# A change to a kernel

A Trainium2 kernel in raw Bass. Each change is traced through the code before it is run; then its result is given, and at the end why.

## The inputs

From the reference program:

~~~python
D_MODEL = 1024
BATCH = 1
SEQ = 512
DEPTH = 2
DEC_BATCH = 8
DEC_SEQ = 8
PAST_LEN = 256
PAGE_SIZE = 128
POOL_WIDTH = D_MODEL // 4
POOL_WINDOWS = (2, 4, 8, 16)
POOL_GROUP_W = POOL_WIDTH // len(POOL_WINDOWS)
POOL_KEEP = max(POOL_WINDOWS) - 1
GMLP_WIDTH = D_MODEL // 4
GMLP_GROUPS = 4
GMLP_GROUP_W = GMLP_WIDTH // GMLP_GROUPS
CHUNK = 128
N_HEADS = 8
HEAD_DIM = 64
N_KV_HEADS = 2
GQA = N_HEADS // N_KV_HEADS
NSA_WIDTH = N_HEADS * HEAD_DIM
ROT_DIM = HEAD_DIM // 4
ROPE_THETA = 500000.0
CMP_LEN = 32
CMP_STRIDE = 16
CMP_HIDDEN = 2 * HEAD_DIM
SEL_LEN = 64
SEL_TOPN = 16
WINDOW = 512
Q_BLOCK = 128
N_EXPERTS = 16
N_EXPERT_GROUPS = 4
EXPERTS_PER_GROUP = N_EXPERTS // N_EXPERT_GROUPS
TOP_K = 2
D_EXPERT = D_MODEL // 4
DN_ALPHA = (2 * DEPTH) ** 0.25
DN_BETA = (8 * DEPTH) ** -0.25
LN_EPS = 1e-5
NEG_INF = -1e30
FORCE = 1e9
IN_SPLITS = (POOL_WIDTH, GMLP_WIDTH, GMLP_WIDTH, NSA_WIDTH, 6 * N_KV_HEADS * HEAD_DIM, 3 * N_HEADS, 3 * D_MODEL)
~~~

The reference program's inputs, by name, type and shape:

~~~text
x_prompt: float32 [1, 512, 1024]
x_sample: float32 [8, 8, 1024]
cache_cmp_kv: float32 [2, 20, 128, 2, 2, 64]
cache_sel_kv: float32 [2, 20, 128, 2, 2, 64]
state_win_kv: float32 [2, 8, 256, 2, 2, 64]
state_pool: float32 [2, 8, 15, 256]
page_table: int32 [8, 2]
w_in: float32 [2, 1024, 5144]
pool_w: float32 [2, 4, 64, 64]
pool_scale: float32 [2, 256]
gmlp_ln_g: float32 [2, 256]
gmlp_ln_b: float32 [2, 256]
gmlp_ws: float32 [2, 4, 128, 128]
gmlp_bs: float32 [2, 4, 128]
cmp_pe: float32 [2, 2, 32, 64]
cmp_w1: float32 [2, 2, 2048, 128]
cmp_b1: float32 [2, 2, 128]
cmp_w2: float32 [2, 2, 128, 64]
w_branch_pool: float32 [2, 256, 1024]
w_branch_gmlp: float32 [2, 256, 1024]
w_branch_nsa: float32 [2, 512, 1024]
w_out: float32 [2, 1024, 1024]
ln1_g: float32 [2, 1024]
ln1_b: float32 [2, 1024]
ln2_g: float32 [2, 1024]
ln2_b: float32 [2, 1024]
w_router: float32 [1024, 16]
b_router: float32 [16]
w_gate: float32 [2, 16, 1024, 256]
w_up: float32 [2, 16, 1024, 256]
w_down: float32 [2, 16, 256, 1024]
~~~

## The kernel

This version passes the check below. Parts that the changes do not touch are left out, as marked.

~~~python
from contextlib import ExitStack
import numpy as np
import concourse.bass as bass
from concourse import mybir
F32 = mybir.dt.float32
F32R = mybir.dt.float32r
I32 = mybir.dt.int32
BF16 = mybir.dt.bfloat16
ALU = mybir.AluOpType
ACT = mybir.ActivationFunctionType
AX = mybir.AxisListType
D, SEQ, L = 1024, 512, 2
B, TS, PAST, PAGE = 8, 8, 256, 128
NS = B * TS
TOK = SEQ + NS
KT_D = D // 128
NT = SEQ // 128
TILES = [128] * NT + [NS]
NTT = len(TILES)
WIN = (2, 4, 8, 16)
KEEP = 15
HD, NH, NKV, GQA = 64, 8, 2, 4
CL, CS = 32, 16
# ... lines 24 to 30 left out
NCH = 4
CW = TM // NCH
# ... lines 33 to 38 left out
MAXCH = 24
# ... lines 40 to 45 left out
               ("chunk", 32), ("gm", 128), ("gms", 64), ("blk", 4), ("rowhead", 4), ("mhalf", NTT), ("gsel", 256), ("lane", 128), ("row1", 1), ("tile128", 2 * NTT),
# ... lines 47 to 57 left out
def constants():
# ... lines 59 to 87 left out
    for w in WIN:
# ... lines 89 to 92 left out
        sb, sr = np.arange(B * KEEP) // KEEP, np.arange(B * KEEP) % KEEP - KEEP
# ... lines 94 to 107 left out
    put("chunk", np.tile(np.arange(32), (128, 1)))
# ... lines 109 to 117 left out
    spare = np.concatenate([np.zeros(MAXCH + 2), TOK + np.arange(MAXCH + 2)])
# ... lines 119 to 122 left out
    for g in range(2):
        for p in range(128):
            gs[(4 * g + p // 32) * 8 + p % 8, g, p] = 1
# ... lines 126 to 131 stand in the diff
    def after(self, ins):
        self.n += 1
        ins.then_inc(self.sem, 1)
        self.eng.wait_ge(self.sem, self.n)
LAYER_NAME = [""]
def sbuf(nc, name, shape, dt):
    return nc.sbuf_tensor(name + LAYER_NAME[0], shape, dt)
def two_types(nc, ctx, name, shape):
    with sbuf(nc, name + "_low", shape, F32R) as low:
        pass
    return ctx.enter_context(sbuf(nc, name, shape, F32)), low
class Ctx:
    pass
def build(nc, io):
    with ExitStack() as ctx:
        k = Ctx()
        k.nc, k.io = nc, io
        LAYER_NAME[0] = ""
        def sb(name, shape, dt=F32):
            return ctx.enter_context(sbuf(nc, name, shape, dt))
        k.sems = []
        k.by_name = {}
        def sem(name):
            if name not in k.by_name:
                k.by_name[name] = ctx.enter_context(nc.semaphore(name))
# ... lines 157 to 159 left out
        k.const = sb("const", [128, NCONST])
        k.c = {n: k.const[:, lo:hi] for n, (lo, hi) in _C.items()}
        k.x = sb("x", [128, NTT, D])
        k.xT, k.xT_low = two_types(nc, ctx, "xT", [128, KT_D, TOK])
        k.oT, k.oT_low = two_types(nc, ctx, "oT", [128, KT_D, TOK])
        k.pt = sb("page_ids", [1, B * PAST // PAGE], I32)
        k.mk = sb("mask16", [128, 6 * 128], BF16)
        k.rk = sb("count16", [128, 2, 128], BF16)
        k.wr = sb("w_router", [128, KT_D, E])
        k.br = sb("b_router", [128, E])
        k.ps = ctx.enter_context(nc.psum_tensor("ps", [128, 8, 512], F32))
        k.ident = k.c["ident"]
        k.pt_in, k.router_in, k.x_in = sem("page_ids_in"), sem("router_in"), sem("x_in")
# ... lines 173 to 178 stand in the diff
            LAYER_NAME[0] = f"_{l + 1}" if l else ""
            k.dve, k.act, k.pool = Steps(nc.vector, dve_s), Steps(nc.scalar, act_s), Steps(nc.gpsimd, pool_s)
            with ExitStack() as phase:
                def sp(name, shape, dt=F32):
                    return phase.enter_context(sbuf(nc, name, shape, dt))
# ... lines 184 to 197 left out
            with ExitStack() as weights:
                k.gu, k.guL = two_types(nc, weights, "gate_up", [128, RING_E, 4096])
                k.dw = weights.enter_context(sbuf(nc, "down", [128, RING_E, 2048], F32))
            k.guH = [t[:, :, :].rearrange("p a t -> p (a t)")[:, 0:4096] for t in (k.oT_low, k.xT_low)]
            k.gu_in = [sem(f"gate_up_in{n}") for n in range(RING_E)]
            k.dw_in = [sem(f"down_in{n}") for n in range(RING_E)]
            k.w_hi, k.w_lo = sem("gate_up_high"), sem("gate_up_low")
# ... lines 205 to 207 left out
            assert sorted(nums) == list(range(min(nums), max(nums) + 1))
            nc.gpsimd.dma_reset(range(min(nums), max(nums) + 1))
            nc.all_engine_barrier(sems_to_clear=range(min(nums), max(nums) + 1))
def first_weights(k, sp, l, u):
    sp.dma_start(k.z_ring[:, u, :].rearrange("p (k n) -> p k n", k=2), k.io["wtm"][l, 0, :, 2 * u:2 * u + 2, :]
                 ).then_inc(k.first_w[u], 16)
# ... lines 214 to 220 stand in the diff
    pages_in, const_in, pages_sorted = sem("cmp_pages_in"), sem("constants_in"), sem("cmp_pages_sorted")
    pe_in = sem("cmp_pe_in")
    unit_done, z_done, z_out = sem("z_unit_done"), sem("z_done"), sem("z_out")
# ... lines 224 to 242 left out
    with ExitStack() as ctx:
        st = ctx.enter_context(sbuf(nc, "v_stats", [128, NTT, 6], F32))
        mv = ctx.enter_context(sbuf(nc, "v_mv", [128, NTT, 2], F32))
        rs = ctx.enter_context(sbuf(nc, "v_rstd", [128, NTT], F32))
        bias = ctx.enter_context(sbuf(nc, "cmp_bias", [128, 4], F32))
        gt = ctx.enter_context(sbuf(nc, "gate_tmp", [128, 2, NKV, 3, 4], F32))
        mx = ctx.enter_context(sbuf(nc, "row_max", [128, 3, NKV], F32))
        den = ctx.enter_context(sbuf(nc, "den", [128, 3, NKV], F32))
        rden = ctx.enter_context(sbuf(nc, "den_inverse", [128, 3, NKV], F32))
        mxc = ctx.enter_context(sbuf(nc, "cmp_max", [128, NT, NH], F32))
        wc = ctx.enter_context(sbuf(nc, "cmp_weight", [128, NT, NH], F32))
        xh = k.oT_low
        with ExitStack() as early:
            def se(name, shape, dt=F32):
                return early.enter_context(sbuf(nc, name, shape, dt))
# ... lines 258 to 261 left out
            pe_rows = se("pe_rows", [128, 2, CL // 2])
            pages = [k.qT[:, :, :].rearrange("p i s -> p (i s)").rearrange("p (h v t) -> p h v t", h=NKV, v=2),
                     se("cmp_pages_b", [128, NKV, 2, 512])[:, :, :, :]]
# ... lines 265 to 273 stand in the diff
            u1 = se("u1", [128, 4, UW])
        dT = k.oT[:, 0:2, :]
        spare = k.oT[:, 4:8, :].rearrange("p a t -> p (a t)")
        bx, bt, hid = (spare[:, n * 4 * NB:(n + 1) * 4 * NB].rearrange("p (n m) -> p n m", n=4) for n in range(3))
        hrep = spare[:, 12 * NB:12 * NB + NKV * 4 * 32].rearrange("p (h i c) -> p h i c", h=NKV, i=4)
        with ExitStack() as late:
            def sl(name, shape, dt=F32):
                return late.enter_context(sbuf(nc, name, shape, dt))
            P = sl("probs", [128, 3, NKV, 512])
# ... lines 283 to 288 left out
        block = ctx.enter_context(nc.Block())
        CHUNKS = (0, 1, 2, "u", 3)
        BANKS = [4 if n == "u" else NTT for n in CHUNKS]
        FIRST = [sum(BANKS[:n]) for n in range(len(CHUNKS) + 1)]
        NRES = FIRST[-1]
        NU = 4 * len(CHUNKS)
        TH = TOK // 2
        width = [512 if CHUNKS[u // 4] == "u" else 2 * CW for u in range(NU)]
# ... lines 297 to 308 left out
        def numbered(without):
            return {n: m for m, n in enumerate(n for n in range(NA) if units[n][0] not in without)}
# ... lines 311 to 314 left out
        first_of = [min(n for n in probs_of if group[n] == gr) for gr in range(len(GROUPS))]
        def columns(n):
            kind, t, i, br = units[n]
# ... lines 318 to 335 stand in the diff
                        sp.dma_start(k.xT[:, ks, :], io["x0T"][:, ks, :]).then_inc(k.x0_in[u], 16)
                        first_weights(k, sp, 0, u)
                    if l == 0 and u == RING - 1:
# ... lines 339 to 349 stand in the diff
                    sp.dma_start(pe_rows[:, :, :], io["peT"][l]).then_inc(pe_in, 16)
                    sp.dma_start(k.small[:, :], io["small"][l]).then_inc(small_in, 16)
                    sp.dma_start(spool[0:B * KEEP, :], io["state_pool2"][l]).then_inc(small_in, 16)
# ... lines 353 to 359 stand in the diff
            sp.wait_ge(roped, 2)
            for n, (op, os) in enumerate([("o_cmp_p", "o_cmp_s"), ("o_sel_p", "o_sel_s"), ("o_win_p", None)]):
                cols = slice(KV0 + 256 * n, KV0 + 256 * (n + 1))
                sp.dma_start(io[op][l].rearrange("(i p) c -> p i c", p=128), k.z[:, 0:NT, cols]).then_inc(k.stored, 16)
                if os:
                    sp.dma_start(io[os][l], k.z[0:NS, NT, cols]).then_inc(k.stored, 16)
                else:
                    for b in range(B):
                        sp.dma_start(io["o_win_s"][l, b, PAST - TS:PAST, :],
                                       k.z[b * TS:(b + 1) * TS, NT, cols]).then_inc(k.stored, 16)
            sp.wait_ge(z_out, NRES)
# ... lines 371 to 380 left out
            for j in range(NPAGES):
                page = sp.value_load(k.pt[0:1, j:j + 1], min_val=0, max_val=N_POOL - 1)
# ... lines 383 to 387 left out
        def _(pool):
            pool.memset(k.z[64:128, NT, :], 0.0).then_inc(z_cleared, 1)
# ... lines 390 to 396 stand in the diff
                at = j % 8 * PAGE // 2
                pool.dma_start(pages[j // 8][:, :, :, at:at + PAGE // 2], io["cmp_pages"][l, page]).then_inc(pages_in, 16)
            pool.wait_ge(const_in, 16)
            for q in range(4):
                unit_ended(pool, NU - 4 + q)
                ks = slice(2 * q, 2 * q + 2)
                pool.tensor_tensor(k.xT[:, ks, :], k.xT_low[:, ks, :].bitcast(F32),
# ... lines 404 to 407 left out
        def project_tensor(pe):
            def product(out, w, x, first, last):
# ... lines 410 to 418 stand in the diff
                    res = FIRST[chunk] + r
                    if q == 0 and res >= 8:
                        pe.wait_ge(z_out, res - 7)
                    for a in range(2):
                        kk = 2 * q + a
# ... lines 424 to 429 stand in the diff
                            at = a * 256 + m * 128
                            last = product(ps[:, res % 8, 0:TH], w(slice(at, at + 128)), x(slice(half * TH, (half + 1) * TH)),
                                           kk == 0, kk == KT_D - 1)
                        else:
                            rows = TILES[r]
                            last = product(ps[0:rows, res % 8, 0:CW], x(slice(r * 128, r * 128 + rows)),
                                           w(slice(a * CW, (a + 1) * CW)), kk == 0, kk == KT_D - 1)
                    if q == 3:
                        last.then_inc(z_done, 1)
                if q < 3:
                    last.then_inc(unit_done, 1)
        def mix_tensor(pe):
# ... lines 442 to 459 left out
            for u in range(4):
                src = k.z[0:NS, NT, Q0 + u * 128:Q0 + (u + 1) * 128]
# ... lines 462 to 530 left out
        def attend_tensor(pe):
# ... lines 532 to 574 left out
            def transposes(n):
# ... lines 576 to 578 left out
                for h in range(NKV):
# ... lines 580 to 591 left out
                    src = P[:, nth_prob[n] % 3, h, :]
# ... lines 593 to 678 left out
        def project_scalar(act):
            def x_high(q):
                if l > 0:
                    return
# ... lines 683 to 701 stand in the diff
                        dst, rows, cols = k.z[0:TILES[r], r, n * CW:(n + 1) * CW], TILES[r], CW
                    act.copy(dst, ps[0:rows, res % 8, 0:cols]).then_inc(z_out, 1)
            def sort_pages(part):
                if part == 0:
                    act.wait_ge(pages_in, 16 * NPAGES)
                if part < 4:
                    half, kv = part // 2, part % 2
                    dst = XT[:, kv, :, :, 32 + 64 * half:96 + 64 * half]
                    src = pages[half][:, :, kv, :].rearrange("p h (m j) -> p j h m", j=CS // 2)
                    act.copy(dst, src).then_inc(pages_sorted, 1)
                else:
                    act.wait_ge(pe_in, 16)
                    for h in range(NKV):
                        last = act.copy(XT[:, :, :, h, UW - 2:UW], pe_rows[:, :, :].rearrange("p v (m j) -> p v j m", j=CS // 2))
# ... lines 716 to 729 left out
        def mix_scalar(act):
            act.wait_ge(z_out, NRES)
            act.activation(k.gates[:, :, :], k.z[:, :, G0:G0 + 24], ACT.Tanh, scale=0.5).then_inc(gate_tanh, 1)
            for u in range(8):
# ... lines 734 to 736 left out
                elif u < 6:
                    act.copy(k.KT[:, u - 4, :], ps[:, u, :]).then_inc(t_out, 1)
# ... lines 739 to 747 left out
            act.copy(k.KTs[:, :, :], ps[:, 1, 0:2 * NS].rearrange("p (u t) -> p u t", u=2)).then_inc(t_out, 1)
# ... lines 749 to 760 left out
        def attend_scalar(act):
# ... lines 762 to 775 left out
            def copies(n):
# ... lines 777 to 779 left out
                for h in range(NKV):
                    act.wait_ge(pt_done, 2 * nth_t[n] + h + 1)
                    if kind == "cmp":
                        act.copy(PTc[:, h, :], ps[:, 4 + h, :]).then_inc(pt_out, 1)
# ... lines 784 to 792 left out
            def output(gr):
                if GROUPS[gr] == "s":
                    act.wait_ge(av_done, nth_value[last_of[gr]] + 1)
                    src = ps[:, 6 + gr % 2, 0:256].rearrange("p (b i t) -> p b i t", b=B, i=4)
# ... lines 797 to 802 left out
                act.copy(k.oT[:, 4 + i, 0:SEQ], ps[:, 6 + gr % 2, :]).then_inc(o_out, 1)
# ... lines 804 to 816 left out
        def project_vector(dve):
            def rope(base, n, step):
# ... lines 819 to 827 left out
                dve.tensor_tensor(half(0), t[0], t[1], ALU.subtract)
                return dve.tensor_tensor(half(8), t[2], t[3], ALU.add)
            def rest(low, src, high):
# ... lines 831 to 841 stand in the diff
            w_low(0)
            x_low(1)
# ... lines 844 to 846 left out
            for u in range(2, NU):
                w_low(u)
                if u == 10:
                    dve.wait_ge(const_in, 16)
                    dve.wait_ge(z_out, FIRST[2])
                    rope(Q0, NH, HD).then_inc(roped, 1)
                    dve.wait_ge(roped, 1)
                if u == 14:
                    dve.wait_ge(z_out, FIRST[3])
# ... lines 856 to 860 left out
        def mix_vector(dve):
            step = k.dve.after
            s = k.s
            dve.wait_ge(z_out, NRES)
# ... lines 865 to 943 left out
        def attend_vector(dve):
# ... lines 945 to 981 left out
            def cmp_shift():
# ... lines 983 to 987 left out
                dve.tensor_tensor(cp[:, :, :, :], s4, mxc[:, :, :].unsqueeze(3).broadcast_to([128, NT, NH, 32]),
                                  ALU.subtract).then_inc(cs_taken, 1)
# ... lines 990 to 1028 left out
STATIC = 14
RING_E = 3
PIECES = 4
PW = 4096 // PIECES
EARLY = 3
class Norm:
# ... lines 1035 to 1046 left out
    def load(self, eng):
        src = self.k.io["ln"][self.k.layer, self.row:self.row + 2, :].unsqueeze(0).broadcast_to([128, 2, D])
        eng.dma_start(self.vec[:, :, :], src).then_inc(self.vec_in, 16)
    def half_stats(self, dve, i, h):
        k, rows = self.k, TILES[i]
        return dve.bn_stats(self.st[0:rows, i, h, :], k.x[0:rows, i, h * 512:(h + 1) * 512])
    def spread(self, dve, i):
        k, rows = self.k, TILES[i]
# ... lines 1055 to 1058 left out
        rows = TILES[i]
# ... lines 1060 to 1063 left out
        k, rows = self.k, TILES[i]
# ... lines 1065 to 1067 left out
        for cols in halves:
# ... lines 1069 to 1072 left out
        for h, cols in enumerate(halves):
# ... lines 1074 to 1078 left out
        k, rows = self.k, TILES[i]
        if i:
            pe.wait_ge(self.t_out, i)
        for kk in range(KT_D):
# ... lines 1083 to 1088 left out
        k, rows = self.k, TILES[i]
# ... lines 1090 to 1094 left out
def merge(k):
    nc, io, l, ps = k.nc, k.io, k.layer, k.ps
    sem = k.sem
    RING, HRING = 4, 3
    HALF = D // 2
    w_in, wo_in = [sem(f"w_in{n}") for n in range(RING)], [sem(f"wo_in{n}") for n in range(4)]
    x_hi, x_lo, w_hi, w_lo = sem("x_high_ready"), sem("x_low_ready"), sem("w_high_ready"), sem("w_low_ready")
    m_hi, m_lo, wo_hi, wo_lo = sem("merged_high"), sem("merged_low"), sem("wo_high"), sem("wo_low")
    unit_done, g_ready, b_out, merged = sem("unit_done"), sem("gate_ready"), sem("branch_out"), sem("merged")
# ... lines 1104 to 1106 left out
    with ExitStack() as ctx:
        def sb(name, shape, dt=F32):
            return ctx.enter_context(sbuf(nc, name, shape, dt))
        w32, wl = two_types(nc, ctx, "w_ring", [128, RING, 1536])
# ... lines 1111 to 1126 left out
        UNIT_AT = (0, 1280, 2560, 4096)
        NG_ = KT_D * 3
        NU = NG_ + 4
        width = [UNIT_AT[u % 3 + 1] - UNIT_AT[u % 3] if u < NG_ else 2 * HALF for u in range(NU)]
        X_PARTS = (("x", 0, 4), ("x", 4, 8), ("o", 0, 2), ("o", 2, 4), ("o", 4, 8))
        @block.sync
        def _(sp):
            for u in range(NU):
                if u >= RING:
                    sp.wait_ge(unit_done, u - RING + 1)
                dst = w32[:, u % RING, 0:width[u]]
                if u < NG_:
                    sp.dma_start(dst, io["wm"][l, u // 3, :, UNIT_AT[u % 3]:UNIT_AT[u % 3 + 1]]).then_inc(w_in[u % RING], 16)
                else:
                    kk = 2 * (u - NG_)
                    sp.dma_start(dst.rearrange("p (k n) -> p k n", k=2), io["wo"][l, :, kk:kk + 2, 0:HALF]
                                 ).then_inc(w_in[u % RING], 16)
            sp.wait_ge(unit_done, NG_)
# ... lines 1145 to 1147 left out
            sp.wait_ge(unit_done, NU)
# ... lines 1149 to 1157 left out
        def _(pe):
# ... lines 1159 to 1164 left out
            for u in range(NG_):
                b, base = u % 3, 4 * (u % 2)
                pe.wait_ge(w_lo, u + 1)
# ... lines 1168 to 1171 left out
                for half, cols in enumerate(HALVES):
                    for kk in range(KT_D):
                        if u == 0 and kk % 4 == 0:
                            pe.wait_ge(x_lo, kk // 4 + 1)
                        product(ps[:, base + half, 0:TH], w(kk), parts(xh, k.xT_low, kk, cols), kk == 0, kk == KT_D - 1)
                ks = TILE_OF[b]
                if u < 3:
                    pe.wait_ge(x_lo, 3 + u)
# ... lines 1180 to 1182 left out
                last.then_inc(unit_done, 1)
            pe.wait_ge(b_out, NG_)
            for q in range(4):
                u = NG_ + q
                pe.wait_ge(w_lo, u + 1)
                pe.wait_ge(m_lo, 2 * q + 2)
                for i, rows in enumerate(TILES):
                    for a in range(2):
                        kk, cols = 2 * q + a, slice(i * 128, i * 128 + rows)
# ... lines 1192 to 1194 left out
                last.then_inc(unit_done, 1)
# ... lines 1196 to 1221 left out
        def _(act):
            def x_high(n):
                what, lo, hi = X_PARTS[n]
                src, dst = (k.xT, xh) if what == "x" else (k.oT, oh)
                act.copy(dst[:, lo:hi, :], src[:, lo:hi, :]).then_inc(x_hi, 1)
            def w_high(u):
                act.wait_ge(w_in[u % RING], 16 * (u // RING + 1))
                if u >= HRING:
                    act.wait_ge(unit_done, u - HRING + 1)
                act.copy(wh[:, u % HRING, 0:width[u]], w32[:, u % RING, 0:width[u]]).then_inc(w_hi, 1)
            def m_high(m):
                act.wait_ge(merged, m + 1)
                act.copy(mh[:, m, :], mT[:, m, :]).then_inc(m_hi, 1)
# ... lines 1235 to 1241 left out
            for u in range(NG_):
                base = 4 * (u % 2)
                w_high(u + 2)
                act.wait_ge(unit_done, u + 1)
# ... lines 1246 to 1254 left out
            for q in range(4):
                act.wait_ge(wo_in[q], 16)
                act.copy(woh[:, 2 * q:2 * q + 2, :], wo32[:, 2 * q:2 * q + 2, :]).then_inc(wo_hi, 1)
            def first_expert_high(q):
                cols = slice(q * PW, (q + 1) * PW)
                act.copy(k.guH[0][:, cols], k.gu[:, 0, cols]).then_inc(k.w_hi, 1)
# ... lines 1261 to 1269 left out
        def _(dve):
            def rest(low, src, high):
                return dve.tensor_tensor(low, src, high.bitcast(F32), ALU.subtract)
            def x_low(n):
                what, lo, hi = X_PARTS[n]
                low, src, high = (k.xT_low, k.xT, xh) if what == "x" else (k.oT_low, k.oT, oh)
                dve.wait_ge(x_hi, n + 1)
                rest(low[:, lo:hi, :], src[:, lo:hi, :], high[:, lo:hi, :]).then_inc(x_lo, 1)
            def w_low(u):
                dve.wait_ge(w_hi, u + 1)
                rest(wl[:, u % RING, 0:width[u]], w32[:, u % RING, 0:width[u]], wh[:, u % HRING, 0:width[u]]).then_inc(w_lo, 1)
# ... lines 1281 to 1314 left out
            dve.wait_ge(unit_done, NU)
# ... lines 1316 to 1329 left out
            for q in range(EARLY):
                cols = slice(q * PW, (q + 1) * PW)
                dve.wait_ge(k.w_hi, q + 1)
                dve.tensor_tensor(k.guL[:, 0, cols], k.gu[:, 0, cols], k.guH[0][:, cols].bitcast(F32), ALU.subtract
                                  ).then_inc(k.w_lo, 1)
# ... lines 1335 to 1346 left out
def experts(k):
    nc, io, l, ps, c = k.nc, k.io, k.layer, k.ps, k.c
# ... lines 1349 to 1352 left out
    gu_in, dw_in, w_hi, w_lo = k.gu_in, k.dw_in, k.w_hi, k.w_lo
    gu, guL, guH, dw = k.gu, k.guL, k.guH, k.dw
    idx_ready, x_in = sem("idx_ready"), [sem("rows_in_a"), sem("rows_in_b")]
    xt_done, xt_hi, xt_lo = sem("rowsT_done"), sem("rowsT_high"), sem("rowsT_low")
    gu_done, tanh_ready, silu_ready, h_ready = sem("gate_up_done"), sem("gate_tanh_ready"), sem("silu_ready"), sem("hidden_ready")
    ht_done, ht_out, dn_done, y_out = sem("hiddenT_done"), sem("hiddenT_out"), sem("down_done"), sem("y_out")
# ... lines 1359 to 1363 left out
    with ExitStack() as outer:
        def so(name, shape, dt=F32):
            return outer.enter_context(sbuf(nc, name, shape, dt))
        so("expert_weights", [128, RING_E, 6144])
        norm = Norm(k, "ln2", 2, EPS / ALPHA ** 2, outer)
        plan = so("plan", [1, 34], I32)
        with ExitStack() as ctx:
            def sb(name, shape, dt=F32):
                return ctx.enter_context(sbuf(nc, name, shape, dt))
            S3 = [128, NTT, E]
            NTAB = MAXCH + 2
            table = sb("slot_table", [128, 2, NTAB], I32)
# ... lines 1376 to 1382 stand in the diff
            wslot, wcol = sb("slot_weight", [128, NTAB]), sb("chunk_weight", [128, 2])
            cum, cumx = sb("cum", [1, 1]), sb("cum_before", [128, E + 1])
            big, pf = sb("cmpbuf", [1, 32, E]), sb("plan_f", [1, 34])
            with ExitStack() as routing:
                def sr(name, shape, dt=F32):
                    return routing.enter_context(sbuf(nc, name, shape, dt))
# ... lines 1389 to 1402 left out
                wt, rest = sr("pair_weight", [128, 2, NTT]), sr("weight_rest", [128, 2, NTT])
                w16 = sr("weight16", [128, 3, 2, NTT], BF16)
# ... lines 1405 to 1410 stand in the diff
                eng.wait_ge(plan_ready, 1)
                return eng.value_load(plan[0:1, 32:33], min_val=1, max_val=(MAXCH - STATIC) // 2)
            @block.sync
            def _(sp):
# ... lines 1415 to 1420 left out
                for n in range(RING_E, STATIC + 1):
                    if n < STATIC:
                        sp.wait_ge(gu_done, n - RING_E + 1)
                        load_gu(fixed_chunk(n), n)
                    if n > RING_E:
                        sp.wait_ge(dn_done, n - RING_E)
                        load_dw(fixed_chunk(n - 1), n - 1)
                with sp.Fori(0, pairs(sp)) as p:
                    two = [looped_chunk(p, a) for a in range(2)]
                    e = [sp.value_load(plan[0:1, bass.ds(ch.n, 1)], min_val=0, max_val=E - 1) for ch in two]
                    for a in range(2):
                        sp.wait_ge(gu_done, two[a].n - 1)
                        load_gu(two[a], e[a])
# ... lines 1434 to 1439 stand in the diff
                flat = both[:, :, :].rearrange("p i e -> p (i e)")
                pe.matmul(ps[:, 1, 0:NTT * E], k.rk[:, 0, :], flat, start=True, stop=False, skip_group_check=True)
                for j, rows in enumerate(TILES):
# ... lines 1443 to 1446 left out
                for a in (1, 0):
                    pe.wait_ge(lanes_ready, 2 - a)
                    for i, rows in enumerate(TILES):
# ... lines 1450 to 1470 left out
                def gate_up(ch):
                    out = ps[:, GB + ch.side, :]
                    for kk in range(KT_D):
                        if kk % 4 == 0:
                            pe.wait_ge(xt_lo, ch.n * 2 + (kk // 4 + 1))
                        if kk % 2 == 0:
                            pe.wait_ge(w_lo, ch.n * PIECES + (kk // 2 + 1))
                        cols = slice(kk * 512, (kk + 1) * 512)
# ... lines 1479 to 1481 left out
                    last.then_inc(gu_done, 1)
# ... lines 1483 to 1487 left out
                def down(ch, first=False):
# ... lines 1489 to 1497 left out
                    last.then_inc(dn_done, 1)
# ... lines 1499 to 1517 left out
            def _(act):
# ... lines 1519 to 1522 left out
                def gate_up_high(ch, early=False, begin=0):
                    act.wait_ge(gu_in[ch.slot], ch.nth * 16)
                    if not early:
                        act.wait_ge(gu_done, ch.n - 1)
                    for q in range(begin, PIECES):
                        cols = slice(q * PW, (q + 1) * PW)
                        act.copy(guH[ch.side][:, cols], gu[:, ch.slot, cols]).then_inc(w_hi, 1)
                def rows_high(count):
                    act.wait_ge(xt_done, count)
                    for h in range(2):
                        act.copy(xTH[:, 4 * h:4 * h + 4, :], ps[:, XB + h, :].rearrange("p (a t) -> p a t", a=4)).then_inc(xt_hi, 1)
                def gate_tanh(ch):
                    act.wait_ge(gu_done, ch.n + 1)
                    act.activation(tgt[ch.side][:, :], ps[:, GB + ch.side, 0:FE], ACT.Tanh, scale=0.5).then_inc(tanh_ready, 1)
                def hidden_copy(ch):
                    act.wait_ge(ht_done, ch.n + 1)
                    act.copy(hT[:, :, :], ps[:, HB, 0:256].rearrange("p (a t) -> p a t", a=2)).then_inc(ht_out, 1)
                def output_copy(ch, early=False):
                    act.wait_ge(dn_done, ch.n + 1)
# ... lines 1542 to 1544 left out
                    act.copy(y[ch.side][:, 512:1024], ps[:, YB + 1, :]).then_inc(y_out, 1)
# ... lines 1546 to 1569 left out
            def _(pool):
# ... lines 1571 to 1602 left out
                with pool.Fori(0, pairs(pool)) as p:
                    for a in range(2):
# ... lines 1605 to 1608 left out
                        pool.wait_ge(y_stored[1 - a], p * 16 + 16 * (STATIC // 2 + a))
                        scatter(a, looked_up(odx[a], 1, p * 2 + (STATIC + a)))
            @block.vector
            def _(dve):
# ... lines 1613 to 1647 left out
                def gate_up_low(ch, pieces=(0, 1, 2, 3)):
                    for q in pieces:
                        cols = slice(q * PW, (q + 1) * PW)
                        dve.wait_ge(w_hi, ch.n * PIECES + (q + 1))
                        dve.tensor_tensor(guL[:, ch.slot, cols], gu[:, ch.slot, cols], guH[ch.side][:, cols].bitcast(F32),
                                          ALU.subtract).then_inc(w_lo, 1)
# ... lines 1654 to 1703 left out
                def plan_chunks():
                    chunk = c["chunk"][0:1, :]
# ... lines 1706 to 1716 left out
                    dve.tensor_copy(plan[:, :], pf[:, :]).then_inc(plan_ready, 1)
                def rows_low(count):
                    for h in range(2):
                        dve.wait_ge(xt_hi, count * 2 - 1 + h)
                        dve.tensor_tensor(xTL[:, 4 * h:4 * h + 4, :], ps[:, XB + h, :].rearrange("p (a t) -> p a t", a=4),
                                          xTH[:, 4 * h:4 * h + 4, :].bitcast(F32), ALU.subtract).then_inc(xt_lo, 1)
# ... lines 1723 to 1739 left out
                with dve.Fori(0, pairs(dve)) as p:
                    two = [looped_chunk(p, a) for a in range(2)]
                    gate_up_low(two[0])
                    for a in range(2):
                        if a == 0:
                            gate_up_low(two[1])
                        dve.tensor_copy(wcol[:, a:a + 1], wslot[:, bass.ds(p * 2 + (STATIC + a), 1)]).then_inc(wcol_ready, 1)
# ... lines 1747 to 1749 left out
        with ExitStack() as ctx:
            block = ctx.enter_context(nc.Block())
            @block.gpsimd
            def _(pool):
                for i in range(NTT):
                    norm.rstd(pool, i)
                n = pool.value_load(plan[0:1, 32:33], min_val=1, max_val=(MAXCH - STATIC) // 2)
# ... lines 1757 to 1783 stand in the diff
                for a in range(2):
# ... lines 1785 to 1794 stand in the diff
                        sp.dma_start(out, k.x[0:rows, i, :]).then_inc(x_stored, 16)
                    sp.wait_ge(x_stored, 16 * NTT)
                sp.wait_ge(k.stored, 16 * k.n_stored)
def layouts(inp):
# ... lines 1799 to 1803 left out
    out["x0T"] = c(np.concatenate([xp, xs], 0).T.reshape(KT_D, 128, TOK).transpose(1, 0, 2))
# ... lines 1805 to 1808 left out
    w = a["w_in"]
    pa, pu, pv, pq, pkv, pg, pm = (w[:, :, s:e] for s, e in ((0, 256), (256, 512), (512, 768), (768, 1280),
                                                             (1280, 2048), (2048, 2072), (2072, 5144)))
    pq = pq.reshape(L, D, NKV, GQA, HD).transpose(0, 1, 3, 2, 4).reshape(L, D, 512)
# ... lines 1813 to 1863 left out
def kernel(**inputs):
# ... lines 1865 to 1868 left out
    io = {n: nc.dram_tensor("in_" + n, v.shape, mybir.dt.from_np(v.dtype), kind="ExternalInput").ap() for n, v in arrays.items()}
    for n, shape in _OUTS:
        io[n] = nc.dram_tensor("out_" + n, shape, F32, kind="ExternalOutput").ap()
    io["x1"] = nc.dram_tensor("x1_rows", (TOK, D), F32).ap()
    io["ys"] = nc.dram_tensor("expert_rows", (SLOTS, D), F32).ap()
# ... lines 1874 to 1882 left out
~~~

## The check

Each version is built for the chip and then run in the instruction-level simulator with its race detector on. The run must end, and the outputs must be finite and agree with the reference within bounds. A version can fail by a data race, a semaphore race, a deadlock, NaN or inf, wrong values, a read of memory that it has not written, or a refusal by the build. The simulator fills memory that was never written with NaN and refuses most reads of bytes that still belong to an earlier tile.

## Change 1, to the kernel above

~~~diff
--- before.py
+++ after.py
@@ -126,6 +126,7 @@
     put("gsel", gs)
     return c
 RING_Z = 4
+AHEAD = 2
 class Steps:
     def __init__(self, eng, sem):
         self.eng, self.sem, self.n = eng, sem, 0
@@ -173,6 +174,10 @@
         k.x0_in = [sem(f"x0T_in{q}") for q in range(4)]
         k.first_w = [sem(f"z_first_w_in{u}") for u in range(RING_Z)]
         k.sems.clear()
+        with ExitStack() as gap:
+            gap.enter_context(sbuf(nc, "below_next_w", [128, 13520], F32))
+            k.next_w, k.next_low = two_types(nc, gap, "next_w", [128, AHEAD, 2 * CW])
+            k.next_high = gap.enter_context(sbuf(nc, "next_w_high", [128, AHEAD, 2 * CW], F32R))
         dve_s, act_s, pool_s = sem("dve_step"), sem("act_step"), sem("pool_step")
         for l in range(L):
             k.layer = l
@@ -214,7 +219,9 @@
 def front(k):
     nc, io, l, ps, c = k.nc, k.io, k.layer, k.ps, k.c
     sem = k.sem
-    RING, HRING = RING_Z, 3
+    RING, HRING = RING_Z, 4
+    DONE = 4 if l else 0
+    SPLIT = DONE + AHEAD if l else 0
     NPAGES = B * PAST // PAGE
     w_in, small_in = [sem(f"z_w_in{n}") for n in range(RING)], sem("small_in")
     x_hi, x_lo, w_hi, w_lo = sem("z_x_high"), sem("z_x_low"), sem("z_w_high"), sem("z_w_low")
@@ -265,9 +272,11 @@
             rt = vn[:, :, :].rearrange("p i c -> p (i c)").rearrange("p (a c) -> p a c", a=4)
             with ExitStack() as rings:
                 if l == 0:
+                    rings.enter_context(sbuf(nc, "below_z_w", [128, 1500], F32))
                     k.z_ring, k.z_ring_low = two_types(nc, rings, "z_w_ring", [128, RING, 2 * CW])
                     k.z_ring_high = rings.enter_context(sbuf(nc, "z_w_high_part", [128, HRING, 2 * CW], F32R))
             w32, wl, wh = k.z_ring, k.z_ring_low, k.z_ring_high
+            k.z_w_in, k.z_split, k.z_done, k.z_units, k.z_results = w_in, (w_hi, w_lo, x_hi, x_lo), z_done, 20, 24
             w1 = se("w1", [128, 2, CS, HID])
             wmT = se("wmT", [128, 4, 128])
             wmsT = se("wmsT", [128, 4, NS])
@@ -318,18 +327,23 @@
             return {"kv": (t + 1) * 128, "scmp": 128, "skv": 320}[kind]
         def vcol(br, h):
             return slice(KV0 + 256 * (br + 1) + 128 + h * HD, KV0 + 256 * (br + 1) + 128 + (h + 1) * HD)
+        assert (NU, NRES) == (k.z_units, k.z_results)
         def unit_ended(eng, u):
+            if u < DONE:
+                return
             if u % 4 == 3:
-                eng.wait_ge(z_done, FIRST[u // 4 + 1])
+                eng.wait_ge(z_done, FIRST[u // 4 + 1] - FIRST[DONE // 4])
             else:
-                eng.wait_ge(unit_done, u // 4 * 3 + u % 4 + 1)
+                eng.wait_ge(unit_done, (u - DONE) // 4 * 3 + u % 4 + 1)
+        def ring_free(eng, u, ring):
+            if u >= ring and not DONE <= u - ring < SPLIT:
+                unit_ended(eng, u - ring)
         k.n_stored = 2 + 5 + B + 1 + B
         @block.sync
         def _(sp):
             for u in range(NU):
                 n, kk = CHUNKS[u // 4], 2 * (u % 4)
-                if u >= RING:
-                    unit_ended(sp, u - RING)
+                ring_free(sp, u, RING)
                 if u < RING:
                     if l == 0:
                         ks = slice(2 * u, 2 * u + 2)
@@ -339,11 +353,12 @@
                         sp.dma_start(k.pt[:, :], io["page_table"]).then_inc(k.pt_in, 16)
                     continue
                 src = io["wu"][l, :, kk:kk + 2, :] if n == "u" else io["wtm"][l, n, :, kk:kk + 2, :]
-                sp.dma_start(w32[:, u % RING, 0:width[u]].rearrange("p (k n) -> p k n", k=2), src
-                             ).then_inc(w_in[u % RING], 16)
+                if u >= SPLIT:
+                    sp.dma_start(w32[:, u % RING, 0:width[u]].rearrange("p (k n) -> p k n", k=2), src
+                                 ).then_inc(w_in[u % RING], 16)
                 if u == RING:
                     sp.dma_start(k.const[:, :], io["consts"]).then_inc(const_in, 16)
-                if u == RING + 2:
+                if u == (RING + 2 if l == 0 else RING + SPLIT):
                     if l == 0:
                         sp.dma_start(k.wr[:, :, :], io["w_router"].rearrange("(k p) e -> p k e", p=128)).then_inc(k.router_in, 16)
                         sp.dma_start(k.br[:, :], io["br"]).then_inc(k.router_in, 16)
@@ -353,7 +368,7 @@
             if l == 0:
                 sp.dma_start(k.x[:, 0:NT, :], io["xp"].rearrange("(i p) d -> p i d", p=128)).then_inc(k.x_in, 16)
                 sp.dma_start(k.x[0:NS, NT, :], io["xs"]).then_inc(k.x_in, 16)
-            sp.wait_ge(z_done, NRES)
+            sp.wait_ge(z_done, NRES - FIRST[DONE // 4])
             sp.dma_start(w1[:, :, :, :], io["w1"][l]).then_inc(w1_in, 16)
             sp.dma_start(io["o_win_s"][l, :, 0:PAST - TS, :], io["state_win"][l, :, TS:PAST, :]).then_inc(k.stored, 16)
             sp.dma_start(io["o_pool_s"][l, :, 0:KEEP - TS, :], io["state_pool"][l, :, TS:KEEP, :]).then_inc(k.stored, 16)
@@ -390,7 +405,7 @@
             pool.wait_ge(z_cleared, 1)
             for h in range(NKV):
                 k.pool.after(pool.memset(k.kcT[(1 - h) * HD:(2 - h) * HD, h, :], 0.0))
-            unit_ended(pool, 0)
+            unit_ended(pool, DONE)
             pool.wait_ge(k.pt_in, 16)
             for j in range(NPAGES):
                 page = pool.value_load(k.pt[0:1, j:j + 1], min_val=0, max_val=N_POOL - 1)
@@ -410,9 +425,10 @@
                 pe.matmul(out, w[0], x[0], start=first, stop=False)
                 pe.matmul(out, w[0], x[1], start=False, stop=False)
                 return pe.matmul(out, w[1], x[0], start=False, stop=last)
-            for u in range(NU):
+            for u in range(DONE, NU):
                 chunk, q = u // 4, u % 4
-                pe.wait_ge(w_lo, u + 1)
+                if u >= SPLIT:
+                    pe.wait_ge(w_lo, u + 1 - SPLIT)
                 if chunk == 0:
                     pe.wait_ge(x_lo, q + 1)
                 for r in range(BANKS[chunk]):
@@ -424,6 +440,8 @@
                         def x(cols):
                             return xh[:, kk, cols], k.xT_low[:, kk, cols]
                         def w(cols):
+                            if u < SPLIT:
+                                return k.next_high[:, u - DONE, cols], k.next_low[:, u - DONE, cols]
                             return wh[:, u % HRING, cols], wl[:, u % RING, cols]
                         if CHUNKS[chunk] == "u":
                             m, half = r // 2, r % 2
@@ -683,19 +701,21 @@
                 act.wait_ge(k.x0_in[q], 16)
                 act.copy(xh[:, 2 * q:2 * q + 2, :], k.xT[:, 2 * q:2 * q + 2, :]).then_inc(x_hi, 1)
             def w_high(u):
+                if u < SPLIT:
+                    return
                 if u < RING:
-                    act.wait_ge(k.first_w[u], 16 * (l + 1))
+                    act.wait_ge(k.first_w[u], 16)
                 else:
-                    act.wait_ge(w_in[u % RING], 16 * (u // RING))
-                if u >= HRING:
-                    unit_ended(act, u - HRING)
+                    act.wait_ge(w_in[u % RING], 16 * (u // RING - (u % RING < SPLIT - DONE)))
+                ring_free(act, u, HRING)
                 act.copy(wh[:, u % HRING, 0:width[u]], w32[:, u % RING, 0:width[u]]).then_inc(w_hi, 1)
             def results(chunk):
                 if chunk == 0:
                     act.wait_ge(z_cleared, 1)
                 for r in range(BANKS[chunk]):
                     res, n = FIRST[chunk] + r, CHUNKS[chunk]
-                    act.wait_ge(z_done, res + 1)
+                    if chunk * 4 >= DONE:
+                        act.wait_ge(z_done, res + 1 - FIRST[DONE // 4])
                     if n == "u":
                         dst, rows, cols = uT[:, r // 2, r % 2 * TH:(r % 2 + 1) * TH], 128, TH
                     else:
@@ -831,11 +851,14 @@
                 return dve.tensor_tensor(low, src, high.bitcast(F32), ALU.subtract)
             def x_low(q):
                 ks = slice(2 * q, 2 * q + 2)
-                if l == 0:
-                    dve.wait_ge(x_hi, q + 1)
+                if l > 0:
+                    return
+                dve.wait_ge(x_hi, q + 1)
                 rest(k.xT_low[:, ks, :], k.xT[:, ks, :], xh[:, ks, :]).then_inc(x_lo, 1)
             def w_low(u):
-                dve.wait_ge(w_hi, u + 1)
+                if u < SPLIT:
+                    return
+                dve.wait_ge(w_hi, u + 1 - SPLIT)
                 rest(wl[:, u % RING, 0:width[u]], w32[:, u % RING, 0:width[u]],
                      wh[:, u % HRING, 0:width[u]]).then_inc(w_lo, 1)
             x_low(0)
@@ -1376,7 +1399,6 @@
             idx = [sb("row_idx_a", [128, 1], I32), sb("row_idx_b", [128, 1], I32)]
             odx = [sb("out_idx_a", [128, 1], I32), sb("out_idx_b", [128, 1], I32)]
             xg = [sb("rows_a", [128, D]), sb("rows_b", [128, D])]
-            xTH, xTL = sb("rowsT_high", [128, KT_D, 128], F32R), sb("rowsT_low", [128, KT_D, 128], F32R)
             tgt = [sb("gtanh_a", [128, FE]), sb("gtanh_b", [128, FE])]
             h1 = [sb("hid_a", [128, FE]), sb("hid_b", [128, FE])]
             hT = sb("hidT", [128, 2, 128])
@@ -1405,6 +1427,7 @@
                 R = sr("slot_lane", [128, 2 * NTT, 128], BF16)
                 unused = sr("slot_unused", [128, 2, NTAB])
             y = [sb("y_a", [128, D]), sb("y_b", [128, D])]
+            xTH, xTL = sb("rowsT_high", [128, KT_D, 128], F32R), sb("rowsT_low", [128, KT_D, 128], F32R)
             block = ctx.enter_context(nc.Block())
             XB, GB, HB, YB = 0, 2, 4, 5
             def pairs(eng):
@@ -1434,6 +1457,16 @@
                     for a in range(2):
                         sp.wait_ge(dn_done, two[a].n - 1)
                         load_dw(two[a], e[a])
+                if l < L - 1:
+                    n = sp.value_load(plan[0:1, 32:33], min_val=1, max_val=(MAXCH - STATIC) // 2)
+                    sp.wait_ge(gu_done, n * 2 + STATIC)
+                    sp.wait_ge(xt_lo, n * 4 + 2 * (STATIC + 1))
+                    for u in range(RING_Z):
+                        first_weights(k, sp, l + 1, u)
+                    sp.wait_ge(dn_done, n * 2 + STATIC)
+                    for u in range(AHEAD):
+                        sp.dma_start(k.next_w[:, u, :].rearrange("p (k n) -> p k n", k=2),
+                                     io["wtm"][l + 1, 1, :, 2 * u:2 * u + 2, :]).then_inc(k.z_w_in[u], 16)
             @block.tensor
             def _(pe):
                 pe.wait_ge(sel_ready, 1)
@@ -1757,27 +1790,68 @@
                 for a in range(2):
                     pool.wait_ge(x_in[a], n * 16 + 16 * (STATIC // 2 + 1))
                 pool.wait_ge(k.stored, 16 * k.n_stored)
+            w_hi, w_lo, x_hi, x_lo = k.z_split
+            rows_of = [slice(i * 128, i * 128 + rows) for i, rows in enumerate(TILES)]
             @block.vector
             def _(dve):
+                def next_low(u):
+                    low, src, high = ((k.z_ring_low[:, u], k.z_ring[:, u], k.z_ring_high[:, u]) if u < RING_Z else
+                                      (k.next_low[:, u - RING_Z], k.next_w[:, u - RING_Z], k.next_high[:, u - RING_Z]))
+                    dve.wait_ge(w_hi, k.z_units + u + 1)
+                    dve.tensor_tensor(low, src, high.bitcast(F32), ALU.subtract).then_inc(w_lo, 1)
+                def next_x_low(i):
+                    dve.wait_ge(x_hi, 4 + i + 1)
+                    cols = rows_of[i]
+                    dve.tensor_tensor(k.xT_low[:, :, cols], k.xT[:, :, cols], k.oT_low[:, :, cols].bitcast(F32),
+                                      ALU.subtract).then_inc(x_lo, 1)
+                if l < L - 1:
+                    for u in range(RING_Z + AHEAD):
+                        next_low(u)
                 for i in range(NTT):
                     dve.wait_ge(xs_in[i], 16)
                     norm.half_stats(dve, i, 0)
                     k.dve.after(norm.half_stats(dve, i, 1))
                     norm.spread(dve, i)
                     norm.normalise(dve, i)
+                    if l < L - 1 and i:
+                        next_x_low(i - 1)
+                if l < L - 1:
+                    next_x_low(NTT - 1)
             @block.tensor
             def _(pe):
+                def first_results(i):
+                    cols, out = rows_of[i], ps[0:TILES[i], i, 0:CW]
+                    weights = [(k.z_ring_high[:, kk // 2, kk % 2 * CW:(kk % 2 + 1) * CW],
+                                k.z_ring_low[:, kk // 2, kk % 2 * CW:(kk % 2 + 1) * CW]) for kk in range(KT_D)]
+                    pe.wait_ge(w_lo, k.z_units + RING_Z)
+                    pe.wait_ge(x_hi, 4 + i + 1)
+                    for kk, (high, low) in enumerate(weights):
+                        pe.matmul(out, k.oT_low[:, kk, cols], high, start=(kk == 0), stop=False)
+                        pe.matmul(out, k.oT_low[:, kk, cols], low, start=False, stop=False)
+                    pe.wait_ge(x_lo, 4 + i + 1)
+                    for kk, (high, low) in enumerate(weights):
+                        last = pe.matmul(out, k.xT_low[:, kk, cols], high, start=False, stop=(kk == KT_D - 1))
+                    last.then_inc(k.z_done, 1)
                 if l < L - 1:
                     for i in range(NTT):
                         norm.transposes(pe, i)
+                        if i:
+                            first_results(i - 1)
+                    first_results(NTT - 1)
             @block.scalar
             def _(act):
                 if l < L - 1:
-                    for i, rows in enumerate(TILES):
+                    for u in range(RING_Z):
+                        act.wait_ge(k.first_w[u], 16 * (l + 2))
+                        act.copy(k.z_ring_high[:, u, :], k.z_ring[:, u, :]).then_inc(w_hi, 1)
+                    for u in range(AHEAD):
+                        act.wait_ge(k.z_w_in[u], 16 * (k.z_units // RING_Z))
+                        act.copy(k.next_high[:, u, :], k.next_w[:, u, :]).then_inc(w_hi, 1)
+                    for i in range(NTT):
                         norm.copies(act, i)
                         act.wait_ge(norm.t_out, i + 1)
-                        cols = slice(i * 128, i * 128 + rows)
-                        act.copy(k.oT_low[:, :, cols], k.xT[:, :, cols])
+                        act.copy(k.oT_low[:, :, rows_of[i]], k.xT[:, :, rows_of[i]]).then_inc(x_hi, 1)
+                    act.wait_ge(k.z_done, k.z_results + NTT)
             @block.sync
             def _(sp):
                 n = sp.value_load(plan[0:1, 32:33], min_val=1, max_val=(MAXCH - STATIC) // 2)
@@ -1785,10 +1859,7 @@
                     sp.wait_ge(y_stored[a], n * 16 + 16 * (STATIC // 2))
                 for i, rows in enumerate(TILES):
                     sp.dma_start(k.x[0:rows, i, :], io["ys"][i * 128:i * 128 + rows, :]).then_inc(xs_in[i], 16)
-                if l < L - 1:
-                    for u in range(RING_Z):
-                        first_weights(k, sp, l + 1, u)
-                else:
+                if l == L - 1:
                     for i, rows in enumerate(TILES):
                         sp.wait_ge(norm.ready, 2 * i + 2)
                         out = io["y_p"][i * 128:(i + 1) * 128, :] if i < NT else io["y_s"]
~~~

### Trace

1. Hunks in order.
- `AHEAD = 2`.
- `build`: a `gap` stack reserves 13520 fp32, then `next_w`/`next_low`, then `next_high`, and frees them.
- `front`: `HRING` 3 to 4; new `DONE`, `SPLIT`.
- Rings: a 1500-word pad below `z_w_ring`, four high slots, and handles `k.z_w_in`, `k.z_split`, `k.z_done`, 20, 24.
- `unit_ended` rebased; new `ring_free`.
- Sync: loads only for u >= `SPLIT`; small loads later in layer 1; the `z_done` total is rebased.
- Pool: `unit_ended(pool, DONE)`.
- Tensor: starts at `DONE`; rebased `w_lo`; `next_*` weights.
- Scalar and vector: `w_high`, `results`, `x_low`, `w_low` skip or rebase.
- Experts: `xTH`, `xTL` move behind `y`; sync loads six weight units of the next layer.
- Last block: splits, five results in banks 0 to 4, new waits; the old weight loads go.

2. Sizes. The wtm columns are 256+256+512+768+24 = 1816, so CW is 454 and a unit is 908 fp32, 3632 B. `BANKS` is 5,5,5,4,5, so `NRES` is 24 and `NU` is 20, which the assertion requires. 454 columns fit one 512-word bank.

3. Are `z_w_in`, `z_done`, `w_hi`, `x_hi` still at their layer-0 values when the last block uses them? Layer 0 loads units 4..19 through `w_in`, four per slot, 64. The `next_w` load adds 16, and the wait is 16*(20//4) = 80. `w_hi` ends at 20, and the wait is 20+u+1. `x_hi` and `x_lo` end at 4 and the waits begin at 5. `z_done` goes 24 to 29. `first_w` is created before `k.sems.clear()`: 16, then 32, and the wait is 16*(0+2) = 32. All fit a clear once per layer. Layer 1 waits from zero, which fits `all_engine_barrier(sems_to_clear=...)` inside the layer loop; its exact place after `experts` is in the lines left out.

4. Layer-1 ring, `DONE` 4, `SPLIT` 6. Units 4,5 load nothing. Unit 6 takes slot 2: `ring_free(6,4)` reaches unit 2, below `DONE`, and returns. Unit 7 is alike. Units 8,9 take slots 0,1, whose previous would-be users 4,5 never used the ring. Unit 10 waits for unit 6, the real last user of slot 2. The high ring has the same modulus. `w_in` waits: u=6 gives 16*(1-0), u=8 gives 16*(2-1), u=10 gives 32, u=16 gives 48; slots 0,1 receive three loads and slots 2,3 four. In layer 0, `DONE <= u-ring < SPLIT` is empty, so every wait remains.

5. Unit counts in layer 1. `unit_ended(4)` waits `unit_done` 1; unit 6 gives 3; unit 7 gives `z_done` 10-5 = 5; unit 16 gives 3*3+1 = 10; unit 19 gives 19. The tensor loop produces exactly 12 and 19. `w_lo` at u=6 waits 1; at u=19 it waits 14, the number of splits done.

6. PSUM handover. `first_results(i)` writes bank i; layer-1 `results(0)` copies res 0..4 from banks 0..4 without `z_done`. The writes were awaited by `act.wait_ge(k.z_done, k.z_results + NTT)` and a barrier follows. Chunk 1 begins at res 5; res 8 returns to bank 0 after `z_out` 1, res 9 to bank 1 after 2. Each bank has its own start. The Trainium skill's PSUM page says `first_mm` clears only its bank and quadrants, so transposes in another bank do no harm. The banks of `norm.transposes` are left out, so their distinctness from 0..4 is not decided here.

7. Can the scalar queue deadlock in layer 1? Unit 4 at res 8 needs `results(0)`. In the old code `w_high(7)` waited for unit 4 ended, which itself needed `z_out` 2, so `results(0)` stands before `w_high(7)` in program order. In layer 1 the first split that waits on the tensor engine is `w_high(10)`, later still. The place of `sort_pages` is left out; pages now wait for unit 4 and `pe_rows` for unit 6, so those calls must follow `results(0)` and the early splits.

8. Last block, ordering. `two_types` frees the low view and reallocates, so low aliases its fp32 tensor. Scalar splits weights first, then per tile `norm.copies`, `t_out`, copy to `oT_low`, `x_hi`. Vector overwrites xT with xT_low only after `x_hi` 4+i+1. Tensor uses high parts after `x_hi` and the low part after `x_lo`. Order: t0, t1, r0, t2, r1. r0 needs `next_x_low(0)`, which follows `normalise(1)`; neither needs r0. t2 needs `normalise(2)`, which also does not. The last tile has `next_x_low(NTT - 1)`. No cycle.

9. Values. The three products high·high, high·low, low·high equal `product`. Units 0..3 are chunk 0; `next_w` loads `wtm[l + 1, 1]` at kk 0,2 and 2,4, which are units 4,5. Layer 1 skips `x_low`, so xT is not split twice. `next_high` is written before the barrier and read under u-4 = 0,1.

10. Where does `next_w` lie? Relative to the persistent top it is 54080 to 61344, and `next_high` reaches 68608. gate_up is 3*16384 = 49152 and down extends to 73728, so both lie inside down. The load waits `dn_done` n*2+14, the total number of chunks: every down product has finished. In the last block `expert_weights` still reserves those bytes. In layer 1 small, pool state and `pe_rows` load at u=10, after unit 6, so not over unread weights. Other phase tensors' places are left out.

11. `first_weights` inside the expert block: who still uses those bytes? Waits are `gu_done` all and `xt_lo` 4n+30. Chunks give 4n+28, so is the wait unreachable? The pool awaits n+8 gathers per side, 2n+16 in all, so rows run ahead of the chunks; one extra transposed chunk gives 2(2n+15) = 4n+30. That agrees, but the loop lines are left out. These waits are what `xTH`/`xTL` need: gate_up reads ended, and the extra chunk's writes ended. Moving these two behind `y` puts them above the bytes the scatter still reads, and the pad raises the ring.

12. Does moved `xTH` overwrite live routing data? Its first write follows `xt_done`, hence transposes, gathers and the finished slot table. `wslot`, `cum`, `cumx`, `big`, `pf` are outside the routing stack. The remaining routing uses are partly unseen; nothing printed conflicts.

13. w1 (16384 B), wmT and wmsT overlay the pad and ring; w1 loads after `z_done` 24 or 19, so all ring reads have ended. The rings grow by 9632 B; the total cannot be formed. Unit 4,5 `w_lo` steps are not awaited by the tensor engine in the block, but the layer barrier stands before layer 1 reads them, and vector issued them before its waited work.

14. Weighing. Every count and printed overlay closes. The riskiest access is the early write of `z_ring` and `next_w` during the experts; `sp.wait_ge(xt_lo, n * 4 + 2 * (STATIC + 1))` and `sp.wait_ge(dn_done, n * 2 + STATIC)` close it. The residual risk is an unseen address or transpose bank giving a race. The forecast is a pass.

Verdict before the run: it passes the check (chance of passing: 75 in 100).

### Result

The version passed the check. It also gave the right result on a Trainium2 chip.

## Why change 1 passed

A near version deadlocked:

~~~text
DeadlockException: Deadlock detected!
simulate(): machine quiescent with 29 timeline(s) still parked — deadlock:
  core 0 I-10690: parked on SemWait { wait: SyncWait { sync_type: semaphore, id: 150, ant_name: Some("cmp_u_done"), wait_mode: sem_ge_imm, wait_value: Some(1), wait_reg: None }, receive_overhead_ns: 8 }
  core 0 I-11212: parked on SemWait { wait: SyncWait { sync_type: semaphore, id: 151, ant_name: Some("cmp_u1_out"), wait_mode: sem_ge_imm, wait_value: Some(1), wait_reg: None }, receive_overhead_ns: 7 }
[cut]
~~~

From that version to this one:

~~~diff
--- before.py
+++ after.py
@@ -369,5 +369,5 @@
                 sp.dma_start(k.x[:, 0:NT, :], io["xp"].rearrange("(i p) d -> p i d", p=128)).then_inc(k.x_in, 16)
                 sp.dma_start(k.x[0:NS, NT, :], io["xs"]).then_inc(k.x_in, 16)
-            sp.wait_ge(z_done, NRES)
+            sp.wait_ge(z_done, NRES - FIRST[DONE // 4])
             sp.dma_start(w1[:, :, :, :], io["w1"][l]).then_inc(w1_in, 16)
             sp.dma_start(io["o_win_s"][l, :, 0:PAST - TS, :], io["state_win"][l, :, TS:PAST, :]).then_inc(k.stored, 16)
~~~

Layer 1 starts its tensor loop at `for u in range(DONE, NU)`, so `project_tensor` raises `z_done` only 24 - 5 = 19 times. The five results of chunk 0 were counted in the preceding layer, and `sems_to_clear` then resets the layer's semaphores. Every total of `z_done` must therefore be rebased. The sync queue's one does so: `sp.wait_ge(z_done, NRES - FIRST[DONE // 4])` asks for 19 in layer 1 and 24 in layer 0.

The near version keeps `sp.wait_ge(z_done, NRES)`. In layer 1 that is 24 against 19, and nothing else in the front phase can add to it. The sync queue stops, so `w1` is never loaded. The message shows waits for `cmp_u_done` and `cmp_u1_out` at 1. Likely these are the compression steps that need `w1`; the list is cut and does not show the sync queue's own wait. The rule comes from the code: a wait must not exceed the increments made since the clear.

By contrast `z_out` keeps its full 24, because `results` still copies chunk 0 and only skips its wait. The printed counts for the early loads also meet their producers, as far as those are printed; the loop that feeds `xt_lo` is left out.

The trace in hindsight. Step 5 decided it, with step 13: layer 1 produces 19, and `w1` loads "after `z_done` 24 or 19". The recount agrees: banks 5, 5, 5, 4, 5 make 24, less 5. Step 11's arithmetic also holds: 2(2n + 15) = 4n + 30.



Steps 6, 7, 10, 11, 12 and 13 rested partly on left-out lines: the transposes' banks, the place of `sort_pages`, other tensors' addresses, the extra transposed chunk, and the routing uses. The pass settles those doubts for the simulator's check, and the right result on the chip agrees with it.

To carry over. When part of a phase's work moves into the previous layer and the semaphores are cleared between, recount every wait on that semaphore, on every queue, against the increments left after the clear.
